# A change to a kernel

A Trainium2 kernel in raw Bass. Each change is traced through the code before it is run; then its result is given, and at the end why.

## The inputs

From the reference program:

~~~python
D_MODEL = 1024
BATCH = 1
SEQ = 256
DEPTH = 1
SSM_EXPAND = 2
SSM_D_INNER = SSM_EXPAND * D_MODEL
SSM_HEAD_DIM = 64
SSM_HEADS = SSM_D_INNER // SSM_HEAD_DIM
SSM_GROUPS = 4
SSM_STATE = 128
SSM_CONV = 4
SSM_CHUNK = 128
SSM_CONV_DIM = SSM_D_INNER + 2 * SSM_GROUPS * SSM_STATE
ATT_HEADS = 16
ATT_HEAD_DIM = 64
ATT_WIDTH = ATT_HEADS * ATT_HEAD_DIM
IDX_HEADS = 8
IDX_HEAD_DIM = 64
TOPK_MAX = 256
Q_BLOCK = 128
NEG_INF = -1e30
MEM_LEN = 256
X_HEADS = 4
X_HEAD_DIM = D_MODEL // X_HEADS
MOE_GROUPS = 4
MOE_EXPERTS_PER_GROUP = 8
MOE_EXPERTS = MOE_GROUPS * MOE_EXPERTS_PER_GROUP
MOE_TOPK = 2
MOE_HIDDEN = 512
EPS = 1e-6
IN_SPLIT_SIZES = (SSM_D_INNER, SSM_CONV_DIM, SSM_HEADS,
                  ATT_WIDTH, ATT_HEAD_DIM, ATT_HEAD_DIM,
                  IDX_HEADS * IDX_HEAD_DIM, IDX_HEAD_DIM, IDX_HEADS,
                  D_MODEL, D_MODEL)
D_IN_PROJ = sum(IN_SPLIT_SIZES)
kernel_name = "hybrid_ssd_dsa_hmoe_block"
~~~

The reference program's inputs, by name, type and shape:

~~~text
x: float32 [1, 256, 1024]
mem: float32 [1, 256, 1024]
norm_mix: float32 [1, 1024]
w_in: float32 [1, 1024, 8936]
conv_w: float32 [1, 3072, 4]
conv_b: float32 [1, 3072]
dt_bias: float32 [1, 32]
a_log: float32 [1, 32]
d_skip: float32 [1, 32]
ssm_norm: float32 [1, 2048]
w_ssm_out: float32 [1, 2048, 1024]
w_att_out: float32 [1, 1024, 1024]
w_mix_out: float32 [1, 1024, 1024]
norm_x: float32 [1, 1024]
norm_mem: float32 [1, 1024]
w_xq: float32 [1, 1024, 1024]
w_xkv: float32 [1, 1024, 2048]
w_xo: float32 [1, 1024, 1024]
norm_moe: float32 [1, 1024]
w_rg: float32 [1, 1024, 4]
b_rg: float32 [1, 4]
w_re: float32 [1, 1024, 32]
b_re: float32 [1, 32]
w_e_gate: float32 [1, 32, 1024, 512]
w_e_up: float32 [1, 32, 1024, 512]
w_e_down: float32 [1, 32, 512, 1024]
norm_final: float32 [1024]
~~~

## The kernel

This version passes the check below. Parts that the changes do not touch are left out, as marked.

~~~python
import concourse.bass as bass
from concourse import mybir
from contextlib import ExitStack
F32 = mybir.dt.float32
F32R = mybir.dt.float32r
I32 = mybir.dt.int32
ACT = mybir.ActivationFunctionType
ALU = mybir.AluOpType
AXX = mybir.AxisListType.X
P = 128
SEQ, D = 256, 1024
NT = SEQ // P
# ... lines 13 to 17 left out
X_HEADS = 4
EXPERTS, GROUPS, PER_GROUP, HID = 32, 4, 8, 512
CAP = 64
PAIRS = EXPERTS // 2
MAX_PASSES = SEQ // CAP
# ... lines 23 to 25 left out
RING = 5
# ... lines 27 to 34 left out
def hybrid_block(nc, x, mem, norm_mix, w_in, conv_w, conv_b, dt_bias, a_log, d_skip, ssm_norm,
# ... lines 36 to 38 left out
    with ctx:
# ... lines 40 to 44 left out
        KB = 1024
# ... lines 46 to 65 left out
        a_hi = place("a_hi", [P, 8, SEQ], "bc", F32R)
        qT = place("qT", [P, 8, SEQ], "q")
        a_lo = place("a_lo", [P, 8, SEQ], "q", F32R)
        xres = place("xres", [P, NT, D], "x")
# ... lines 70 to 90 left out
        comb_all = place("comb_all", [P, NT, MAX_PASSES * EXPERTS], "misc", skip=16 * KB)
# ... lines 92 to 100 left out
        st = sb("st", [P, 480])
# ... lines 102 to 109 left out
        vx = memn
# ... lines 111 to 123 left out
        pXT = flat_work[:, 2048:3072].rearrange("p (n w) -> p n w", n=2)
# ... lines 125 to 154 left out
        S = place("S", [P, NT, 4, CAP], "work", F32R)
# ... lines 156 to 159 left out
        bank = [ctx.enter_context(nc.psum_tensor(f"bank{i}", [P, 512], F32)) for i in range(8)]
# ... lines 161 to 178 left out
        ms_ready = sem("ms_ready")
        rstd_done = sem("rstd_done")
        xn_ready = sem("xn_ready")
# ... lines 182 to 202 left out
        r_ready, seg_ready, dec_ready, m_ready, y_ready, y_used = (
            sem(n) for n in ("r_ready", "seg_ready", "dec_ready", "m_ready", "y_ready", "y_used"))
        yg_ready, sq_ready, ssq_mm, ssq_rows = (sem(n) for n in ("yg_ready", "sq_ready", "ssq_mm", "ssq_rows"))
        y_hi_done, y_lo_done = sem("y_hi_done"), sem("y_lo_done")
        pv_lo, mix_ready, mix_hi, mix_lo, xo_lo = (
            sem(n) for n in ("pv_lo", "mix_ready", "mix_hi", "mix_lo", "xo_lo"))
        gn_ms, gn_rstd = sem("gn_ms"), sem("gn_rstd")
        xs_ready, xmx_ready, xexp_done, xpn_ready, xpt_ready, xpt_evac, xo_ready, xo_evac = (
            sem(n) for n in ("xs_ready", "xmx_ready", "xexp_done", "xpn_ready", "xpt_ready", "xpt_evac",
                             "xo_ready", "xo_evac"))
        rl_ready, rexp_in, rexp_done, rmask, rpos = (
            sem(n) for n in ("rl_ready", "rexp_in", "rexp_done", "rmask", "rpos"))
        counts_read, comb_ready = sem("counts_read"), sem("comb_ready")
        route_ready = sem("route_ready")
        m_sel, m_gath, m_xg, m_silu, m_h, m_tr, m_ht, m_ts, m_st, m_yhi, m_ylo, m_sc = (
            sem("moe_" + n) for n in ("selected", "gathered", "xg", "silu", "h", "transposed", "hT", "slots_turned", "slots_out",
                                      "y_hi", "y_lo", "scattered"))
        xn_hi_done, xn_lo_done = sem("xn_hi_done"), sem("xn_lo_done")
        group_used, down_left = sem("group_used"), sem("down_left")
        residual_in = sem("residual_in")
# ... lines 223 to 228 stand in the diff
            g = 6 * pair + off
            if g == 1:
                return MOE_RING, 16
            return turn_of(g) % MOE_RING, 16 * (turn_of(g) // MOE_RING + 1)
        def loop_place(j, o, off):
            g = turn_of(LOOPED) + 6 * o + off
# ... lines 235 to 237 left out
            return s, 16 * (past + each.index(6 * o + off) + 1) + 16 * len(each) * j
        steps = (["k", "ki", "tm"] + [f"qi{b}" for b in range(4)] + [f"bc{b}" for b in range(8)]
# ... lines 240 to 242 left out
                 + [f"vx{c}{i}" for c in range(2) for i in range(NT)] + [f"qx{b}" for b in range(8)]
                 + [f"xo{c}{i}" for c in range(2) for i in range(NT)])
        STEP = {s: n for n, s in enumerate(steps)}
        by_dve = [s[:2] in ("ao", "so", "mo", "xo") for s in steps]
# ... lines 247 to 250 left out
        def wait_evac(eng, name_or_n):
            n = STEP[name_or_n] if isinstance(name_or_n, str) else name_or_n
            if by_dve[n]:
                eng.wait_ge(evac_dve, sum(by_dve[:n + 1]))
            elif by_conv[n]:
                eng.wait_ge(conv_done, n - CONV_0 + 1)
            else:
                eng.wait_ge(evac_act, sum(by_act[:n + 1]))
# ... lines 259 to 306 left out
        def _(sp):
# ... lines 308 to 332 left out
            for i in range(NT):
                sp.dma_start(xres[:, i, :], x[0, P * i:P * i + P, :]).then_inc(x_in, 16)
            sp.dma_start(g_mix, norm_mix[0, :].rearrange("(p t) -> p t", t=KT)).then_inc(gmix_in, 16)
            for n, (name, src, k) in enumerate(units):
                if n >= RING:
                    wait_used(sp, n - RING)
                dst = raw_w[:, n % RING, 0:unit_len(n)].rearrange("p (t n) -> p t n", t=k)
                if n < len(PIECES):
                    for d0, s0, w in PIECES[n]:
                        sp.dma_start(dst[:, :, d0:d0 + w], cols(w_in, s0, w)).then_inc(landed[n], 16)
                else:
                    sp.dma_start(dst, src).then_inc(landed[n % RING], 16)
                if n == 2:
                    for dst, src in small_dmas:
                        sp.dma_start(dst, src).then_inc(prm_in, 16)
                if name == "ao3":
                    sp.wait_ge(y_ready, 16)
                    for i in range(NT):
                        sp.dma_start(memx[:, i, :], mem[0, P * i:P * i + P, :]).then_inc(mem_in, 16)
                if name == "so4":
                    sp.wait_ge(proj_ready, STEP["g15"] + 1)
                    for i in range(NT):
                        sp.dma_start(xres[:, i, :], x[0, P * i:P * i + P, :]).then_inc(x_in, 16)
# ... lines 356 to 358 left out
                if name == "vx00":
                    sp.wait_ge(mix_ready, 8)
                    first_load(2, 0)
                    first_load(2, 1)
                if name == "xo00":
                    first_load(3, 0)
            def over_ring(g, a, raw_slot=None, hi_slot=None):
# ... lines 366 to 372 stand in the diff
            over_ring(5, 1, hi_slot=2)
            over_ring(6, 0, raw_slot=0)
            over_ring(6, 1, raw_slot=1)
            over_ring(7, 0, raw_slot=2)
# ... lines 377 to 381 left out
            sp.wait_ge(rl_ready, 2)
            first_load(9, 0)
            sp.wait_ge(residual_in, 1)
            sp.wait_ge(xn_lo_done, NT)
            first_load(8, 1)
            for g in range(MOE_RING + 1, MOE_GROUPS):
                sp.wait_ge(group_used, 1 if g == MOE_RING + 1 else g - MOE_RING + 1)
                for a in range(2):
                    load_part(turn_of(g) % MOE_RING, a, 2 * (g // 6) + a, *load_of(g % 6), by_columns=g >= MOE_GROUPS - 2)
            sp.wait_ge(route_ready, 1)
            n_pass = sp.value_load(n_it[0:1, 1:2], min_val=1, max_val=MAX_PASSES)
            with sp.If(n_pass > 1):
                with sp.Fori(1, n_pass) as r:
                    with sp.Fori(0, PAIRS // 2) as j:
                        for m in range(12):
                            used = m - 9 if m >= 9 else m + 9 - 12 if m < 3 else m - 12
                            sp.wait_ge(group_used, MOE_GROUPS * r + 12 * j + used + 1)
                            for a in range(2):
                                load_part((turn_of(LOOPED) + m) % MOE_RING, a, 4 * j + 2 * (m // 6) + a, *load_of(m % 6),
                                          by_columns=m >= 10)
            for i in range(NT):
                sp.wait_ge(f_out, i + 1)
                sp.dma_start(out[0, P * i:P * i + P, :], outb[:, i, :]).then_inc(stored, 16)
            sp.wait_ge(stored, 16 * NT)
        @block.gpsimd
        def _(pool):
            chain = [0]
            def link(ins):
                chain[0] += 1
                ins.then_inc(pool_chain, 1)
                pool.wait_ge(pool_chain, chain[0])
# ... lines 413 to 415 left out
            nc.gpsimd.memset(st[:, 470:474], 0.0).then_inc(ident_ready, 1)
# ... lines 417 to 423 left out
            nc.gpsimd.memset(st[:, 475:476], 0.0).then_inc(consts, 1)
# ... lines 425 to 461 left out
            def gate_y(b):
                pool.wait_ge(y_used, b + 1)
# ... lines 464 to 482 left out
        def _(act):
            chain = [0]
            def link(ins):
                chain[0] += 1
                ins.then_inc(act_chain, 1)
                act.wait_ge(act_chain, chain[0])
# ... lines 489 to 500 left out
            def transposed_hi(dst):
                for i in range(NT):
                    for q in range(2):
                        g = group[0]
                        act.wait_ge(tr_gain, g + 1)
                        nc.scalar.activation(dst[:, 4 * q:4 * q + 4, P * i:P * i + P],
                                             tr_tmp[:, g % 2, :].rearrange("p (k t) -> p k t", k=4), ACT.Copy)\
                            .then_inc(tr_hi, 1)
                        group[0] += 1
            def norm_stats(n, src, junk_to, between=None):
                for i in range(NT):
                    last = nc.scalar.activation(junk_to[:, i, :], src[:, i, :], ACT.Square,
                                                accum_out=st[:, 4 * n + i:4 * n + i + 1])
                last.then_inc(ssq_done, 1)
                if between is not None:
                    split_hi_through(between)
                act.wait_ge(ms_ready, n + 1)
                nc.scalar.activation(st[:, 4 * n + 2:4 * n + 4], st[:, 4 * n + 2:4 * n + 4], ACT.Sqrt)\
                    .then_inc(rstd_done, 1)
            def warm_sqrt():
                nc.scalar.activation(st[:, 474:475], st[:, 470:471], ACT.Sqrt)
            def norm_stats_by_tile(prefix, n, junk_to):
                warm_sqrt()
                for c in range(2):
                    for i in range(NT):
                        wait_evac(act, f"{prefix}{c}{i}")
                        k = 140 + 4 * (n - 2) + 2 * i + c
                        last = nc.scalar.activation(junk_to[:, i, 512 * c:512 * c + 512],
                                                    xres[:, i, 512 * c:512 * c + 512], ACT.Square,
                                                    accum_out=st[:, k:k + 1])
# ... lines 531 to 540 stand in the diff
                    split_hi_through(UN[FIRST_STEP[name]] + 2)
                act.wait_ge(proj_ready, n + 1)
                src = bank[bank_no[n]][:, 0:SEQ] if src is None else src
                nc.scalar.activation(dst, src, ACT.Copy, scale=scale).then_inc(evac_act, 1)
# ... lines 545 to 547 left out
            norm_stats(0, xres, xn0)
# ... lines 549 to 557 left out
            nc.scalar.activation(st[:, 160:224], st[:, 160:224], ACT.Exp).then_inc(dt_exp, 1)
# ... lines 559 to 570 left out
            def conv_out(n):
                act.wait_ge(conv_done, n + 1)
                dst = bc[:, n, :] if n < 8 else ysT[:, n - 8, :]
                nc.scalar.activation(dst, cacc[:, n % 4, :], ACT.Silu).then_inc(conv_silu, 1)
# ... lines 575 to 584 left out
            for n, name in enumerate(xbc):
# ... lines 586 to 588 left out
                if n == 14:
                    act.wait_ge(acs_ready, 1)
                    nc.scalar.activation(acs_rows[:, :], bank[6][:, 128:384], ACT.Copy).then_inc(acs_hi, 1)
# ... lines 592 to 606 left out
            def values_hi(b):
                act.wait_ge(pv_ready, b + 1)
                nc.scalar.activation(a_hi[:, b, :], bank[6 + b % 2][:, 0:SEQ], ACT.Copy).then_inc(pv_evac, 1)
# ... lines 610 to 664 left out
            norm_stats(1, memx, memn, between=UN["ao2"] + 2)
            act.wait_ge(gn_ms, 1)
            nc.scalar.activation(rs_bc, rs_bc, ACT.Sqrt).then_inc(gn_rstd, 1)
            split_hi_through(UN["ao3"] + 2)
            transposed_hi(u_hi)
            for b in range(8):
                split_hi_through(UN[f"so{b}"] + 2)
                if b >= 1:
                    act.wait_ge(mix_ready, b)
                    nc.scalar.activation(a_hi[:, b - 1, :], mix_tmp[:, (b - 1) % 2, :], ACT.Copy).then_inc(mix_hi, 1)
            act.wait_ge(mix_ready, 8)
            nc.scalar.activation(a_hi[:, 7, :], mix_tmp[:, 1, :], ACT.Copy).then_inc(mix_hi, 1)
# ... lines 677 to 680 left out
            def mem_values(c):
                for i in range(NT):
                    n = STEP[f"vx{c}{i}"]
                    evac(f"vx{c}{i}", vx[:, i, 512 * c:512 * c + 512], src=bank[n % 2][:, :])
            mem_values(0)
            transposed_hi(a_hi)
# ... lines 687 to 692 stand in the diff
                    act.wait_ge(xmx_ready, n + 1)
                    if h >= 2:
                        act.wait_ge(xpt_ready, h - 1)
                    nc.scalar.activation(pX[:, 2 * (h % 2) + i, 0:256], bank[4 + i][:, 0:256], ACT.Exp,
# ... lines 697 to 710 stand in the diff
                act.wait_ge(rstd_done, 5 + i)
                nc.scalar.activation(xn_hi[:, i, :, :], xres[:, i, :].rearrange("p (c k) -> p k c", k=KT), ACT.Copy,
                                     scale=st[:, 14 + i:15 + i]).then_inc(xn_hi_done, 1)
            act.wait_ge(rexp_in, 1)
            nc.scalar.activation(rt[:, 80:88], rt[:, 80:88], ACT.Exp).then_inc(rexp_done, 1)
            act.wait_ge(rexp_in, 2)
            nc.scalar.activation(rt[:, 256:320], rt[:, 256:320], ACT.Exp).then_inc(rexp_done, 1)
            act.wait_ge(xpt_ready, X_HEADS)
            act.dma_start(gain_f, norm_final.rearrange("(o d) -> o d", o=1).to_broadcast([P, D]))\
                .then_inc(gainf_in, 16)
            def silu_and_y_hi(used, by_columns, left):
                act.wait_ge(group_used, used + 2)
                nc.scalar.activation(hs, bank[4][:, :], ACT.Silu).then_inc(m_silu, 1)
                for c in range(2):
                    if c == 1 or by_columns:
# ... lines 726 to 728 left out
                    nc.scalar.activation(y_pair_hi[:, c, :], bank[2 + c][:, :], ACT.Copy).then_inc(m_yhi, 1)
            for n in range(PAIRS - 2):
                silu_and_y_hi(6 * n, False, n + 1)
            act.wait_ge(route_ready, 1)
            n_more = act.value_load(n_it[0:1, 2:3], min_val=1, max_val=PAIRS // 2 * (MAX_PASSES - 1) + 1)
# ... lines 734 to 744 left out
            for i in range(NT):
                act.wait_ge(f_ms, i + 1)
                nc.scalar.activation(st[:, 136 + i:137 + i], st[:, 136 + i:137 + i], ACT.Sqrt).then_inc(f_rstd, 1)
        @block.vector
        def _(dve):
            chain = [0]
            def link(ins):
                chain[0] += 1
                ins.then_inc(dve_chain, 1)
                dve.wait_ge(dve_chain, chain[0])
            tt, ts_, stt = nc.vector.tensor_tensor, nc.vector.tensor_scalar, nc.vector.scalar_tensor_tensor
            group, split, split_groups = [0], [0], [0]
            def split_lo_through(n):
                while split[0] <= min(n, len(units) - 1):
# ... lines 759 to 762 left out
                    tt(lo_w[:, m % RING, 0:w], raw_w[:, m % RING, 0:w], hi_w[:, m % HI_RING, 0:w].bitcast(F32),
                       ALU.subtract).then_inc(lo_done, 1)
# ... lines 765 to 768 left out
            def norm_rows(n, src, dst):
# ... lines 770 to 772 left out
                nc.vector.reciprocal(st[:, c + 2:c + 4], st[:, c + 2:c + 4]).then_inc(ms_ready, 1)
                dve.wait_ge(rstd_done, n + 1)
                for i in range(NT):
                    ts_(dst[:, i, :], src[:, i, :], st[:, c + 2 + i:c + 3 + i], None, ALU.mult).then_inc(xn_ready, 1)
            def columns_of(i, gain, hiT, loT, tiles=1):
                def low(i, q, g):
                    dve.wait_ge(tr_hi, g + 1)
                    blk = (slice(None), slice(4 * q, 4 * q + 4), slice(P * i, P * i + P))
                    tt(loT[blk], tr_tmp[:, g % 2, :].rearrange("p (k t) -> p k t", k=4), hiT[blk].bitcast(F32),
                       ALU.subtract).then_inc(tr_evac, 1)
# ... lines 783 to 798 left out
            def rows_turned(c, i):
                g = group[0]
                dve.wait_ge(tr_ready, g + 1)
                nc.vector.tensor_copy(tT[:, 4 * c:4 * c + 4, P * i:P * i + P],
                                      bank[2 + g % 2][:, :].rearrange("p (k t) -> p k t", k=4)).then_inc(tr_evac, 1)
                group[0] += 1
# ... lines 805 to 826 left out
            stt(e1, dt, -2.0, r, ALU.mult, ALU.add).then_inc(dt_exp_in, 1)
# ... lines 828 to 845 left out
            for b in range(4):
# ... lines 847 to 858 left out
                nc.vector.tensor_copy(st[:, 472:473], st[:, 473:474]).then_inc(idx_used, 1)
# ... lines 860 to 868 left out
            def cb_out(g):
# ... lines 870 to 873 left out
                tt(cbm[:, g, 256:384], ps[:, 256:384], tri[:, :], ALU.mult).then_inc(cb_done, 1)
            def decay_biases():
# ... lines 876 to 880 left out
                tt(bias3[:, 1, :], bias3[:, 1, :], bias3[:, 0, :], ALU.add).then_inc(acs_done, 1)
# ... lines 882 to 902 left out
            for j in range(4):
# ... lines 904 to 907 left out
                if j == 1:
                    link(ts_(selm[:, :], isc[:, :], TAKEN, -1.0, ALU.is_equal, ALU.add))
                    stt(selm[:, :], selm[:, :], -NEG, caus[:, :], ALU.mult, ALU.add).then_inc(mask_ready, 1)
# ... lines 911 to 916 left out
            def softmax_in(b):
                dve.wait_ge(sc_ready, b + 1)
                c = 72 + 4 * (b % 2)
                for a in range(2):
# ... lines 921 to 924 left out
                    tt(pb, bank[4 + a][:, 0:384], albi[:, a, :], ALU.add).then_inc(sc_used, 1)
                dve.wait_ge(sc_used, 2 * b + 2)
                for a in range(2):
# ... lines 928 to 930 left out
                    last = nc.vector.tensor_reduce(out=st[:, c + 2 * a + 1:c + 2 * a + 2], in_=pb[:, 128:384],
                                                   axis=AXX, op=ALU.max, negate=True)
                last.then_inc(mx_ready, 1)
            def sums(b):
                c = 80 + 4 * (b % 2)
                dve.wait_ge(exp_done, b + 1)
                nc.vector.reciprocal(st[:, c + 16:c + 20], st[:, c:c + 4]).then_inc(rcp_ready, 1)
# ... lines 938 to 956 left out
            def y_out(b):
                dve.wait_ge(y_ready, b + 1)
                stt(ysT[:, b, :], ysT[:, b, :], dskip[:, b:b + 1], bank[6 + b % 2][:, 0:SEQ], ALU.mult, ALU.add)\
                    .then_inc(y_used, 1)
# ... lines 961 to 996 left out
            def att_gate(b):
# ... lines 998 to 1001 left out
                tt(gates[:, 8 + b, :], bank[n % 2][:, 0:SEQ], gates[:, 8 + b, :], ALU.mult).then_inc(evac_dve, 1)
            for b in range(8):
                att_gate(b)
                if b == 1:
                    dve.wait_ge(ssq_mm, 4)
                    nc.vector.tensor_copy(rs_bc, bank[2][:, 0:SEQ]).then_inc(ssq_rows, 1)
                if b == 2:
                    dve.wait_ge(ssq_mm, 5)
                    link(ts_(rs_bc, bank[2][:, SEQ:2 * SEQ], 1.0 / (32 * D_INNER), EPS, ALU.mult, ALU.add))
                    nc.vector.reciprocal(rs_bc, rs_bc).then_inc(gn_ms, 1)
# ... lines 1012 to 1019 left out
            for b in range(8):
                n = STEP[f"so{b}"]
                split_lo_through(UN[f"so{b}"] + 2)
                link(tt(gates[:, b, :], gates[:, b, :], rs_bc, ALU.mult))
# ... lines 1024 to 1029 left out
                tt(m, bank[n % 2][:, 0:SEQ], gates[:, b, :], ALU.mult).then_inc(evac_dve, 1)
                wait_evac(dve, n)
                tt(m, m, gates[:, 8 + b, :], ALU.add).then_inc(mix_ready, 1)
                dve.wait_ge(mix_hi, b + 1)
                tt(a_lo[:, b, :], m, a_hi[:, b, :].bitcast(F32), ALU.subtract).then_inc(mix_lo, 1)
            def residual_add(prefix, c, i):
                n = STEP[f"{prefix}{c}{i}"]
                dve.wait_ge(proj_ready, n + 1)
                d = xres[:, i, 512 * c:512 * c + 512]
                tt(d, bank[n % 2][:, :], d, ALU.add).then_inc(evac_dve, 1)
                split_lo_through(UN[f"{prefix}00"] + 3 + 2 * c + i)
            def inverse_mean_of_rows(nn, i):
                dve.wait_ge(ssq_done, 2 * nn - 1 + i)
                r, k = st[:, 4 * nn + 2 + i:4 * nn + 3 + i], 140 + 4 * (nn - 2) + 2 * i
                inverse_mean(r, st[:, k:k + 1], st[:, k + 1:k + 2]).then_inc(ms_ready, 1)
                return r
            def residual_and_norm(prefix, nn, dst):
                split_lo_through(UN[f"{prefix}00"] + 2)
# ... lines 1048 to 1058 stand in the diff
            residual_and_norm("mo", 2, xn1)
            split_lo_through(UN["vx10"])
            columns_of(0, g_x, a_hi, a_lo, NT)
            split_lo_through(UN["qx0"])
# ... lines 1063 to 1073 stand in the diff
                    dve.wait_ge(xs_ready, n + 1)
                    nc.vector.tensor_reduce(out=st[:, 104 + n:105 + n], in_=bank[4 + i][:, 0:256], axis=AXX,
                                            op=ALU.max, negate=True).then_inc(xmx_ready, 1)
                for i in range(NT):
                    n = NT * h + i
                    dve.wait_ge(xexp_done, n + 1)
                    link(nc.vector.reciprocal(st[:, 120 + n:121 + n], st[:, 112 + n:113 + n]))
                    pb = pX[:, 2 * (h % 2) + i, 0:256]
# ... lines 1082 to 1088 stand in the diff
                    cross_lo(h - 1)
            cross_lo(X_HEADS - 1)
            split_lo_through(UN["xo00"] + 2)
            residual_add("xo", 0, 0)
            residual_add("xo", 0, 1)
            for i in range(NT):
                rows_turned(0, i)
            residual_add("xo", 1, 0)
            inverse_mean_of_rows(3, 0)
            residual_add("xo", 1, 1)
            for i in range(NT):
                rows_turned(1, i)
            inverse_mean_of_rows(3, 1)
            iota_b = iota64[:, :].unsqueeze(1).to_broadcast([P, 4, CAP])
            def select(turn):
                for i in range(NT):
                    pc = pos_all[:, i, bass.ds(4 * turn, 4)].unsqueeze(2).to_broadcast([P, 4, CAP])
                    last = tt(S[:, i, :, :], iota_b, pc, ALU.is_equal)
                last.then_inc(m_sel, 1)
            def rows_lo(i):
                dve.wait_ge(xn_hi_done, i + 1)
                stt(xn_lo[:, i, :, :], xres[:, i, :].rearrange("p (c k) -> p k c", k=KT), st[:, 14 + i:15 + i],
                    xn_hi[:, i, :, :].bitcast(F32), ALU.mult, ALU.subtract).then_inc(xn_lo_done, 1)
            def per_tile(c0, n):
                return rt[:, c0:c0 + NT * n].rearrange("p (i n) -> p i n", i=NT)
            def over(v, n):
                return v.unsqueeze(2).to_broadcast([P, NT, n])
            L, gmx, tmp2, ge, oh_g = per_tile(0, 36), rt[:, 72:74], rt[:, 76:78], per_tile(80, 4), per_tile(88, 4)
            top8, first2, pen = per_tile(96, 8), per_tile(112, 8), per_tile(448, 4)
            em, em_left, e_exp, msk, cmb = (per_tile(128 + 64 * k, EXPERTS) for k in range(5))
            most, passes, scale2, sum2 = rt[:, 500:501], rt[:, 501:502], rt[:, 456:458], rt[:, 458:460]
            link(nc.vector.memset(first2, TAKEN))
            for i in range(NT):
                dve.wait_ge(rl_ready, i + 1)
                dve.wait_ge(rstd_done, 5 + i)
# ... lines 1124 to 1126 left out
            link(nc.vector.tensor_reduce(out=gmx, in_=glog, axis=AXX, op=ALU.max))
            link(tt(oh_g, glog, over(gmx, GROUPS), ALU.is_equal))
            link(tt(oh_g, oh_g, rev4.unsqueeze(1).to_broadcast([P, NT, GROUPS]), ALU.mult))
            link(nc.vector.tensor_reduce(out=tmp2, in_=oh_g, axis=AXX, op=ALU.max))
            link(tt(oh_g, oh_g, over(tmp2, GROUPS), ALU.is_equal))
            link(ts_(pen, oh_g, -1.0, -NEG, ALU.add, ALU.mult))
            link(tt(em.rearrange("p i (g e) -> p i g e", g=GROUPS),
                    L[:, :, 4:36].rearrange("p i (g e) -> p i g e", g=GROUPS),
                    pen.unsqueeze(3).to_broadcast([P, NT, GROUPS, PER_GROUP]), ALU.add))
# ... lines 1136 to 1143 left out
            ts_(msk, em_left, TAKEN, None, ALU.is_equal).then_inc(rmask, 1)
            tt(ge, glog, over(gmx, GROUPS), ALU.subtract).then_inc(rexp_in, 1)
            tt(e_exp, em, top8[:, :, 0:1].to_broadcast([P, NT, EXPERTS]), ALU.subtract).then_inc(rexp_in, 1)
            rows_lo(0)
            dve.wait_ge(rmask, 1)
            dve.wait_ge(rpos, 1)
            link(tt(pos_all[:, :, 0:EXPERTS], bank[5][:, 0:64].rearrange("p (i n) -> p i n", i=NT), msk, ALU.mult))
# ... lines 1151 to 1166 stand in the diff
                        ALU.add)
                nc.vector.memset(pos_all[:, :, MAX_PASSES * EXPERTS:], -1000.0)
                dve.wait_ge(counts_read, 1)
                link(ts_(passes, most, CAP + 0.5, 1.0, ALU.is_gt, ALU.add))
                for k in range(2, MAX_PASSES):
                    link(stt(passes, most, CAP * k + 0.5, passes, ALU.is_gt, ALU.add))
                ts_(n_it[:, 0:1], passes, float(PAIRS), None, ALU.mult)
                ts_(n_it[:, 2:3], passes, float(PAIRS // 2), float(1 - PAIRS // 2), ALU.mult, ALU.add)
                nc.vector.tensor_copy(n_it[:, 1:2], passes).then_inc(route_ready, 1)
            def gathered_out(turn, first_bank=(2, 3, 2, 3)):
                for q in range(4):
                    dve.wait_ge(m_gath, 4 * turn + q + 1)
                    gb = g_moe[:, 2 * q:2 * q + 2].unsqueeze(2).to_broadcast([P, 2, 4 * CAP])
                    tt(xg[:, 2 * q:2 * q + 2, :], bank[first_bank[q]][:, :].rearrange("p (k j) -> p k j", k=2), gb,
                       ALU.mult).then_inc(m_xg, 1)
            def slots_out(n, o, scattered=None):
                dve.wait_ge(m_ts, n + 1)
                if scattered is not None:
# ... lines 1185 to 1189 left out
            def pair_of_experts(n, o, scattered, used, left, next_turn=None, by_columns=False):
                slots_out(n, o, scattered)
                if next_turn is not None:
                    select(next_turn)
                dve.wait_ge(m_st, n + 1)
                dve.wait_ge(m_silu, n + 1)
                dve.wait_ge(group_used, used + 4)
                stt(hh, hs, slot_w[:, o:o + 1], bank[5][:, :], ALU.mult, ALU.mult).then_inc(m_h, 1)
                dve.wait_ge(m_tr, n + 1)
                nc.vector.tensor_copy(hT[:, :, :], bank[4][:, :].rearrange("p (k j) -> p k j", k=4)).then_inc(m_ht, 1)
                if next_turn is not None:
                    gathered_out(next_turn)
                for c in range(2):
                    if c == 1 or by_columns:
                        dve.wait_ge(group_used, used + 5 + c)
                    else:
# ... lines 1206 to 1212 stand in the diff
                                n // 2 + 1 if n % 2 == 1 and n < PAIRS - 3 else None)
                if n == 0:
                    dve.wait_ge(route_ready, 1)
            n_more = dve.value_load(n_it[0:1, 2:3], min_val=1, max_val=PAIRS // 2 * (MAX_PASSES - 1) + 1)
            with dve.Fori(0, n_more) as j:
                select(j + PAIRS // 2 - 1)
                gathered_out(j + PAIRS // 2 - 1, (4, 5, 4, 5))
                for o in range(2):
                    n = 2 * j + PAIRS - 2 + o
                    pair_of_experts(n, o, n - 1, 12 * j + LOOPED + 6 * o, j + PAIRS - 1, by_columns=o == 1)
            for i in range(NT):
                dve.wait_ge(f_ssq, i + 1)
                inverse_mean(st[:, 136 + i:137 + i], st[:, 128 + 2 * i:129 + 2 * i], st[:, 129 + 2 * i:130 + 2 * i])\
                    .then_inc(f_ms, 1)
            dve.wait_ge(gainf_in, 16)
            for i in range(NT):
                dve.wait_ge(f_rstd, i + 1)
                for c in range(2):
                    last = stt(outb[:, i, 512 * c:512 * c + 512], acc_bank[i][c][:, :], st[:, 136 + i:137 + i],
# ... lines 1232 to 1234 left out
        def _(pe):
            mm, tp = nc.tensor.matmul, nc.tensor.transpose
# ... lines 1237 to 1244 left out
            u_parts, m_parts, a_parts, y_parts = (u_hi, u_lo), (u_hi, m_lo), (a_hi, a_lo), (y_hi, y_lo)
            def transposes_of(xn, i, split=True):
                pe.wait_ge(xn_ready, group[0] // 2 + 1)
# ... lines 1248 to 1270 left out
            def tm_steps(prefix, c, act_parts, sem=None, halves=None, between=None):
                banks = {}
                for half in range(2):
                    w = use_unit(f"{prefix}{c}{half}")
                    if sem is not None:
                        pe.wait_ge(sem, halves[half])
                    if half == 1 and between is not None:
                        between()
                    for i in range(NT):
                        if half == 0:
                            banks[i] = bank_of(f"{prefix}{c}{i}")
                        for k in range(4):
                            last = product(banks[i][:, :], [x[:, 4 * half + k, P * i:P * i + P] for x in act_parts],
                                           [x[:, k, :] for x in w], half == 0 and k == 0, half == 1 and k == 3)
                        if half == 1:
                            last.then_inc(proj_ready, 1)
# ... lines 1287 to 1298 left out
            mm(bank[5][:, 0:16], sel2[:, :], drow[:, :], start=True, stop=True).then_inc(prm_tr, 1)
# ... lines 1300 to 1424 left out
            for b in range(16):
# ... lines 1426 to 1433 left out
                if b >= 2:
                    pe.wait_ge(y_used, b - 1)
# ... lines 1436 to 1444 left out
            for b in range(8):
# ... lines 1446 to 1450 left out
                if b == 2:
                    pe.wait_ge(ssq_rows, 1)
                    mm(bank[2][:, SEQ:2 * SEQ], ones[:, :], rs_bc, start=True, stop=True).then_inc(ssq_mm, 1)
# ... lines 1454 to 1469 left out
            tm_steps("vx", 0, m_parts)
            transposes(xn1)
            tm_steps("vx", 1, m_parts)
            pe.wait_ge(tr_evac, 12)
            for b in range(8):
                if b % 2 == 0:
                    w = use_unit(f"qx{b // 2}")
                fm_step(f"qx{b}", w, P * (b % 2), a_parts)
            wait_evac(pe, "qx7")
            def x_scores(h):
                for i in range(NT):
# ... lines 1481 to 1484 left out
                    for c in range(2):
                        last = mm(bank[4 + i][:, 0:256], qxT[:, 2 * h + c, P * i:P * i + P], kxT[:, 2 * h + c, :],
# ... lines 1487 to 1489 left out
            for h in range(X_HEADS):
                if h + 1 < X_HEADS:
# ... lines 1492 to 1494 left out
                    pe.wait_ge(xpt_evac, h)
                for m in range(2):
                    for i in range(NT):
                        last = tp(bank[2][:, 256 * m + P * i:256 * m + P * i + P],
# ... lines 1499 to 1514 stand in the diff
                pe.wait_ge(tr_evac, g - 1)
                for k in range(4):
                    last = tp(bank[2 + g % 2][:, P * k:P * k + P], xres[:, i, 512 * c + P * k:512 * c + P * k + P], ident[:, :])
                last.then_inc(tr_ready, 1)
                group[0] += 1
            def router_logits(c, i):
                pe.wait_ge(tr_evac, 13 + 2 * c + i)
                for k in range(4 * c, 4 * c + 4):
# ... lines 1523 to 1530 stand in the diff
            for c in range(2):
                for i in range(NT):
                    router_logits(c, i)
            def residual_sum(i, c):
                return mm(acc_bank[i][c][:, :], ident[:, :], xres[:, i, 512 * c:512 * c + 512], start=True,
# ... lines 1536 to 1540 left out
            mm(bank[5][:, 0:32], tri[:, :], m_t[:, 0, :], start=True, stop=True)
            mm(bank[5][:, 32:64], ones[:, :], m_t[:, 0, :], start=True, stop=False)
            mm(bank[5][:, 32:64], tri[:, :], m_t[:, 1, :], start=False, stop=True)
            mm(bank[5][:, 64:96], ones[:, :], m_t[:, 0, :], start=True, stop=False)
            mm(bank[5][:, 64:96], ones[:, :], m_t[:, 1, :], start=False, stop=True).then_inc(rpos, 1)
            residual_sum(1, 1).then_inc(residual_in, 1)
            def gather(turn, b0=2):
                pe.wait_ge(m_sel, turn + 1)
                for q in range(4):
                    if q >= 2:
                        pe.wait_ge(m_xg, 4 * turn + q - 1)
                    for k in (2 * q, 2 * q + 1):
                        for i in range(NT):
                            for part in (xn_hi, xn_lo):
                                last = mm(bank[b0 + q % 2][:, 256 * (k % 2):256 * (k % 2) + 256], part[:, i, k, :], S[:, i, :, :],
                                          start=(i == 0 and part is xn_hi), stop=(i == NT - 1 and part is xn_lo))
                    last.then_inc(m_gath, 1)
            def first_gather():
                pe.wait_ge(m_sel, 1)
                pe.wait_ge(xn_hi_done, NT)
                for part in (xn_hi, xn_lo):
                    if part is xn_lo:
                        pe.wait_ge(xn_lo_done, NT)
                    for q in range(4):
                        if part is xn_hi and q == 3:
# ... lines 1566 to 1572 stand in the diff
                            last.then_inc(m_gath, 1)
            def first_layer(ps, where, off, o, rows_at=None):
                for h in range(2):
                    s, landed_at = where(off + h)
# ... lines 1577 to 1584 stand in the diff
                                      w[:, k % (KT // 2), :], start=(k == 0), stop=(k == KT - 1))
                    last.then_inc(group_used, 1)
            def slots_turned(n, o):
                for i in range(NT):
                    tp(bank[2][:, P * i:P * i + P], S[:, i, 2 * o:2 * o + 2, :].bitcast(F32), ident[:, :])
                for i in range(NT):
                    last = mm(bank[2][:, 256:258], S[:, i, 2 * o:2 * o + 2, :].bitcast(F32), comb_all[:, i, bass.ds(2 * n, 2)],
                              start=(i == 0), stop=(i == NT - 1))
                last.then_inc(m_ts, 1)
            def scatter(o, i, cols=(0, 1)):
                for c in cols:
                    for y in (y_pair_hi, y_pair_lo):
                        last = mm(acc_bank[i][c][:, :], ST[o][:, i, :], y[:, c, :], start=False, stop=False,
                                  skip_group_check=True)
                return last
            def second_layer(where):
                for h in range(2):
# ... lines 1602 to 1604 left out
                    for c in range(2):
                        for k in (2 * h, 2 * h + 1):
                            for a in range(2):
                                w = moe_slot[s][a][:, :].rearrange("p (t n) -> p t n", t=2)
                                last = mm(bank[2 + c][64 * a:64 * a + 64, :], hT[:, k, CAP * a:CAP * a + CAP],
# ... lines 1610 to 1624 left out
            def pair_of_experts(n, o, where, rows_at=None, first=False, next_turn=None, by_columns=False):
                if not first:
                    pe.wait_ge(m_ht, n)
                first_layer(bank[4], where, GATE, o, rows_at)
                if first:
                    pe.wait_ge(comb_ready, 1)
                else:
                    pe.wait_ge(m_yhi, 2 * n)
                    pe.wait_ge(m_ylo, 2 * n)
                slots_turned(n, o)
                first_layer(bank[5], where, UP, o)
                if not first:
                    scatter(1 - o, 0)
                pe.wait_ge(m_h, n + 1)
                for k in range(4):
                    last = tp(bank[4][:, P * k:P * k + P], hh[:, k::4], ident[:, :])
                last.then_inc(m_tr, 1)
                if not first:
                    scatter(1 - o, 1).then_inc(m_sc, 1)
                pe.wait_ge(m_st, n + 1)
                if next_turn is not None:
                    gather(next_turn)
                    pe.wait_ge(m_xg, 4 * next_turn + 4)
                pe.wait_ge(m_ht, n + 1)
                if by_columns:
                    second_layer_by_columns(where)
# ... lines 1651 to 1659 stand in the diff
            with pe.Fori(0, n_more) as j:
                gather(j + PAIRS // 2 - 1, 4)
                for o in range(2):
                    pair_of_experts(2 * j + PAIRS - 2 + o, o, lambda off: loop_place(j, o, off),
                                    rows_at=4 * j + 4 * (PAIRS // 2 - 1) if o == 0 else None, by_columns=o == 1)
            for c in range(2):
                pe.wait_ge(m_yhi, 4 * n_more + 2 * PAIRS - 5 + c)
                pe.wait_ge(m_ylo, 4 * n_more + 2 * PAIRS - 5 + c)
                for i in range(NT):
                    scatter(1, i, (c,)).then_inc(moe_done, 1)
_INS = ["x", "mem", "norm_mix", "w_in", "conv_w", "conv_b", "dt_bias", "a_log", "d_skip", "ssm_norm",
        "w_ssm_out", "w_att_out", "w_mix_out", "norm_x", "norm_mem", "w_xq", "w_xkv", "w_xo", "norm_moe",
# ... lines 1672 to 1690 left out
~~~

## The check

Each version is built for the chip and then run in the instruction-level simulator with its race detector on. The run must end, and the outputs must be finite and agree with the reference within bounds. A version can fail by a data race, a semaphore race, a deadlock, NaN or inf, wrong values, a read of memory that it has not written, or a refusal by the build. The simulator fills memory that was never written with NaN and refuses most reads of bytes that still belong to an earlier tile.

## Change 1, to the kernel above

~~~diff
--- before.py
+++ after.py
@@ -223,6 +223,7 @@
         moe_done, f_ssq, f_ms, f_rstd, f_out, stored = (
             sem(n) for n in ("moe_done", "f_ssq", "f_ms", "f_rstd", "f_out", "stored"))
         GATE, UP, DOWN = 0, 2, 4
+        FIRST_ROWS = (4, 2, 3, 5)
         def turn_of(g):
             return g if g == 0 else g - 1
         def ring_place(pair, off):
@@ -366,7 +367,7 @@
                 wait_used(sp, max(n for n in range(len(units)) if raw_slot == n % RING or hi_slot == n % HI_RING))
                 first_load(g, a)
             over_ring(3, 1, raw_slot=3)
-            sp.wait_ge(xo_ready, 2 * X_HEADS)
+            sp.wait_ge(xo_ready, X_HEADS)
             first_load(4, 0)
             first_load(4, 1)
             over_ring(5, 0, raw_slot=4)
@@ -531,10 +532,10 @@
                         if c == 1:
                             last.then_inc(ssq_done, 1)
                         split_hi_through(UN[f"{prefix}00"] + 3 + 2 * c + i)
-                        if c == 1:
-                            act.wait_ge(ms_ready, 2 * n - 1 + i)
-                            r = st[:, 4 * n + 2 + i:4 * n + 3 + i]
-                            nc.scalar.activation(r, r, ACT.Sqrt).then_inc(rstd_done, 1)
+                for i in range(NT):
+                    act.wait_ge(ms_ready, 2 * n - 1 + i)
+                    r = st[:, 4 * n + 2 + i:4 * n + 3 + i]
+                    nc.scalar.activation(r, r, ACT.Sqrt).then_inc(rstd_done, 1)
             def evac(name, dst, scale=1.0, src=None):
                 n = STEP[name]
                 if name in FIRST_STEP:
@@ -687,6 +688,10 @@
             mem_values(1)
             for b in range(8):
                 evac(f"qx{b}", qxT[:, b, :], scale=(D // X_HEADS) ** -0.5)
+            def cross_hi(h):
+                act.wait_ge(xo_ready, h + 1)
+                nc.scalar.activation(a_hi[:, 2 * h:2 * h + 2, :], bank[6 + h % 2][:, :].rearrange("p (c t) -> p c t", c=2),
+                                     ACT.Copy).then_inc(xo_evac, 1)
             for h in range(X_HEADS):
                 for i in range(NT):
                     n = NT * h + i
@@ -697,14 +702,8 @@
                                          bias=st[:, 104 + n:105 + n],
                                          accum_out=st[:, 112 + n:113 + n]).then_inc(xexp_done, 1)
                 if h >= 1:
-                    for c in range(2):
-                        act.wait_ge(xo_ready, 2 * (h - 1) + c + 1)
-                        nc.scalar.activation(a_hi[:, 2 * (h - 1) + c, :], bank[6 + c][:, 0:SEQ], ACT.Copy)\
-                            .then_inc(xo_evac, 1)
-            for c in range(2):
-                act.wait_ge(xo_ready, 2 * (X_HEADS - 1) + c + 1)
-                nc.scalar.activation(a_hi[:, 2 * (X_HEADS - 1) + c, :], bank[6 + c][:, 0:SEQ], ACT.Copy)\
-                    .then_inc(xo_evac, 1)
+                    cross_hi(h - 1)
+            cross_hi(X_HEADS - 1)
             split_hi_through(UN["xo00"] + 2)
             norm_stats_by_tile("xo", 3, xn2)
             for i in range(NT):
@@ -1048,11 +1047,11 @@
                 for c in range(2):
                     for i in range(NT):
                         residual_add(prefix, c, i)
-                        if c == 1:
-                            wait_evac(dve, f"{prefix}{c}{i}")
-                            r = inverse_mean_of_rows(nn, i)
-                            dve.wait_ge(rstd_done, 2 * nn - 1 + i)
-                            ts_(dst[:, i, :], xres[:, i, :], r, None, ALU.mult).then_inc(xn_ready, 1)
+                for i in range(NT):
+                    wait_evac(dve, f"{prefix}1{i}")
+                    r = inverse_mean_of_rows(nn, i)
+                    dve.wait_ge(rstd_done, 2 * nn - 1 + i)
+                    ts_(dst[:, i, :], xres[:, i, :], r, None, ALU.mult).then_inc(xn_ready, 1)
             for j in range(4):
                 split_lo_through(UN[f"kx{j}"] + 2)
             dve.wait_ge(x_in, 64)
@@ -1063,11 +1062,9 @@
             for j in range(4):
                 split_lo_through(UN[f"qx{j}"] + 2)
             def cross_lo(h):
-                for c in range(2):
-                    b = 2 * h + c
-                    dve.wait_ge(xo_evac, b + 1)
-                    tt(a_lo[:, b, :], bank[6 + c][:, 0:SEQ], a_hi[:, b, :].bitcast(F32), ALU.subtract)\
-                        .then_inc(xo_lo, 1)
+                dve.wait_ge(xo_evac, h + 1)
+                tt(a_lo[:, 2 * h:2 * h + 2, :], bank[6 + h % 2][:, :].rearrange("p (c t) -> p c t", c=2),
+                   a_hi[:, 2 * h:2 * h + 2, :].bitcast(F32), ALU.subtract).then_inc(xo_lo, 1)
             for h in range(X_HEADS):
                 for i in range(NT):
                     n = NT * h + i
@@ -1082,7 +1079,7 @@
                     ts_(pb, pb, st[:, 120 + n:121 + n], None, ALU.mult).then_inc(xpn_ready, 1)
                 dve.wait_ge(xpt_ready, h + 1)
                 if h >= 1:
-                    dve.wait_ge(xo_ready, 2 * h)
+                    dve.wait_ge(xo_ready, h)
                 nc.vector.tensor_copy(pXT[:, 0, 0:256], bank[2][:, 0:256])
                 nc.vector.tensor_copy(pXT[:, 1, 0:256], bank[2][:, 256:512]).then_inc(xpt_evac, 1)
                 if h >= 1:
@@ -1151,16 +1148,17 @@
             select(0)
             nc.vector.tensor_reduce(out=most, in_=bank[5][:, 64:96], axis=AXX, op=ALU.max).then_inc(counts_read, 1)
             rows_lo(1)
-            dve.wait_ge(rexp_done, 2)
-            link(nc.vector.tensor_reduce(out=tmp2, in_=ge, axis=AXX, op=ALU.add))
-            link(tt(cmb, e_exp, msk, ALU.mult))
-            link(nc.vector.tensor_reduce(out=sum2, in_=cmb, axis=AXX, op=ALU.add))
-            link(tt(scale2, sum2, tmp2, ALU.mult))
-            link(nc.vector.reciprocal(scale2, scale2))
-            link(tt(cmb, cmb, over(scale2, EXPERTS), ALU.mult))
-            for k in range(MAX_PASSES):
-                last = nc.vector.tensor_copy(comb_all[:, :, EXPERTS * k:EXPERTS * k + EXPERTS], cmb)
-            last.then_inc(comb_ready, 1)
+            def combine_weights():
+                dve.wait_ge(rexp_done, 2)
+                link(nc.vector.tensor_reduce(out=tmp2, in_=ge, axis=AXX, op=ALU.add))
+                link(tt(cmb, e_exp, msk, ALU.mult))
+                link(nc.vector.tensor_reduce(out=sum2, in_=cmb, axis=AXX, op=ALU.add))
+                link(tt(scale2, sum2, tmp2, ALU.mult))
+                link(nc.vector.reciprocal(scale2, scale2))
+                link(tt(cmb, cmb, over(scale2, EXPERTS), ALU.mult))
+                for k in range(MAX_PASSES):
+                    last = nc.vector.tensor_copy(comb_all[:, :, EXPERTS * k:EXPERTS * k + EXPERTS], cmb)
+                last.then_inc(comb_ready, 1)
             def later_passes():
                 for k in range(1, MAX_PASSES):
                     ts_(pos_all[:, :, EXPERTS * k:EXPERTS * k + EXPERTS], pos_all[:, :, 0:EXPERTS], -1.0 * CAP * k, None,
@@ -1206,7 +1204,8 @@
                         dve.wait_ge(down_left, left)
                     dve.wait_ge(m_yhi, 2 * n + 1 + c)
                     tt(y_pair_lo[:, c, :], bank[2 + c][:, :], y_pair_hi[:, c, :].bitcast(F32), ALU.subtract).then_inc(m_ylo, 1)
-            gathered_out(0, (2, 3, 4, 5))
+            gathered_out(0, FIRST_ROWS)
+            combine_weights()
             later_passes()
             for n in range(PAIRS - 2):
                 pair_of_experts(n, n % 2, n - 1 if n >= 2 else None, 6 * n, n + 1,
@@ -1499,16 +1498,16 @@
                                   pX[:, 2 * (h % 2) + i, P * m:P * m + P], ident[:, :])
                 last.then_inc(xpt_ready, 1)
                 pe.wait_ge(xpt_evac, h + 1)
+                if h == 0:
+                    pe.wait_ge(y_used, 16)
+                elif h >= 2:
+                    pe.wait_ge(xo_lo, h - 1)
                 for c in range(2):
-                    if h == 0:
-                        pe.wait_ge(y_used, 16)
-                    else:
-                        pe.wait_ge(xo_lo, 2 * (h - 1) + c + 1)
                     for m in range(2):
                         f0 = 256 * h + P * c
-                        last = mm(bank[6 + c][:, 0:SEQ], vx[:, m, f0:f0 + P], pXT[:, m, 0:256],
+                        last = mm(bank[6 + h % 2][:, 256 * c:256 * c + 256], vx[:, m, f0:f0 + P], pXT[:, m, 0:256],
                                   start=(m == 0), stop=(m == 1))
-                    last.then_inc(xo_ready, 1)
+                last.then_inc(xo_ready, 1)
             def rows_turned(c, i):
                 g = group[0]
                 wait_evac(pe, f"xo{c}{i}")
@@ -1523,8 +1522,8 @@
                     last = mm(bank[4 + i][:, 0:36], tT[:, k, P * i:P * i + P], wr[:, k, :], start=(k == 0), stop=(k == KT - 1))
                 if c == 1:
                     last.then_inc(rl_ready, 1)
-            tm_steps("xo", 0, a_parts, xo_lo, (4, 8))
-            tm_steps("xo", 1, a_parts, xo_lo, (4, 8), between=lambda: [rows_turned(0, i) for i in range(NT)])
+            tm_steps("xo", 0, a_parts, xo_lo, (2, 4))
+            tm_steps("xo", 1, a_parts, xo_lo, (2, 4), between=lambda: [rows_turned(0, i) for i in range(NT)])
             pe.wait_ge(xexp_done, 8)
             for i in range(NT):
                 rows_turned(1, i)
@@ -1566,7 +1565,7 @@
                             pe.wait_ge(counts_read, 1)
                         for k in (2 * q, 2 * q + 1):
                             for i in range(NT):
-                                last = mm(bank[2 + q][:, 256 * (k % 2):256 * (k % 2) + 256], part[:, i, k, :], S[:, i, :, :],
+                                last = mm(bank[FIRST_ROWS[q]][:, 256 * (k % 2):256 * (k % 2) + 256], part[:, i, k, :], S[:, i, :, :],
                                           start=(part is xn_hi and k % 2 == 0 and i == 0),
                                           stop=(part is xn_lo and k % 2 == 1 and i == NT - 1), skip_group_check=True)
                         if part is xn_lo:
@@ -1577,8 +1576,8 @@
                     for a in range(2):
                         pe.wait_ge(moe_landed[s][a], landed_at)
                     for k in range(KT // 2 * h, KT // 2 * h + KT // 2):
-                        if rows_at is not None and k in (0, 6):
-                            pe.wait_ge(m_xg, rows_at + (3 if k == 0 else 4))
+                        if rows_at is not None and k % 2 == 0:
+                            pe.wait_ge(m_xg, rows_at + k // 2 + 1)
                         for a in range(2):
                             w = moe_slot[s][a][:, :].rearrange("p (t n) -> p t n", t=KT // 2)
                             last = mm(ps[64 * a:64 * a + 64, :], xg[:, k, P * o + CAP * a:P * o + CAP * a + CAP],
@@ -1651,9 +1650,8 @@
                 else:
                     second_layer(where)
             first_gather()
-            pe.wait_ge(m_xg, 4)
             for n in range(PAIRS - 2):
-                pair_of_experts(n, n % 2, lambda off: ring_place(n, off), first=n == 0,
+                pair_of_experts(n, n % 2, lambda off: ring_place(n, off), rows_at=0 if n == 0 else None, first=n == 0,
                                 next_turn=n // 2 + 1 if n % 2 == 1 and n < PAIRS - 3 else None)
             pe.wait_ge(route_ready, 1)
             n_more = pe.value_load(n_it[0:1, 2:3], min_val=1, max_val=PAIRS // 2 * (MAX_PASSES - 1) + 1)
~~~

### Trace

1. Hunks in order.
 - Constant: adds `FIRST_ROWS = (4, 2, 3, 5)`, the PSUM banks of the first gather.
 - sp: `xo_ready` threshold goes from `2 * X_HEADS` = 8 to 4 before `first_load(4, 0)`.
 - act, `norm_stats_by_tile`: the Sqrt steps leave the (c, i) loop for a loop after it; `ms_ready`, `rstd_done`, `st`.
 - act, `cross_hi`: one copy per head of a whole bank 6 + h%2 into two blocks of `a_hi`; `xo_ready`, `xo_evac` count heads.
 - dve, `residual_and_norm`: statistics and scaling move after all four residual adds.
 - dve, `cross_lo`: one subtract per head from bank 6 + h%2; `xo_evac`, `xo_lo`.
 - dve: `pXT` reuse wait becomes `xo_ready >= h`.
 - dve: routing weights become `combine_weights()`, called after `gathered_out(0, FIRST_ROWS)`.
 - pe: cross-attention values go to halves of bank 6 + h%2, with new waits.
 - pe: `tm_steps("xo", ...)` halves become (2, 4).
 - pe: `first_gather` uses `FIRST_ROWS[q]`.
 - pe, `first_layer`: waits on `m_xg` at every even k, threshold `rows_at + k // 2 + 1`.
 - pe: `pe.wait_ge(m_xg, 4)` goes, and pair 0 gets `rows_at=0`.

2. sp wait. `xo_ready` now rises once per head, after the c = 1 matmuls. TensorE matmuls complete in program order by the Trainium skill's page on TensorE, so count h+1 covers both c. The old 8 and the new 4 both mean that all heads have been multiplied. Closed.

3. Norm order, "mo", nn = 2. DVE runs adds (0,0), (0,1), (1,0), (1,1), then waits `ssq_done >= 3` and `>= 4`. ACT runs squares after each `evac_dve`, incrementing `ssq_done` at c = 1, i = 0 and 1, then waits `ms_ready >= 3` and `>= 4`, giving `rstd_done` 3 and 4. Can these block each other? ACT's squares and splits need only the adds and `split_lo_through` of the same indices, which DVE does inside `residual_add` before its first statistics wait. The slot-use conditions of the split helper are partly left out, but nothing printed makes PE's next units wait for the normalised rows: `tm_steps("vx", 0, m_parts)` precedes `transposes(xn1)`. ACT's junk writes to `xn1` all precede the Sqrt that DVE waits for. For "xo", DVE calls `inverse_mean_of_rows(3, 0)` between adds (1,0) and (1,1). It needs square (1,0), which ACT issues after add (1,0) only. DVE goes on to add (1,1) without waiting for a Sqrt. No cycle.

4. Cross attention on PE. h = 0 writes bank 6 after `y_used >= 16`; h = 1 writes bank 7 under the same earlier wait. h = 2 writes bank 6 after `xo_lo >= 1`, which is `cross_lo(0)`, the last reader of bank 6; it in turn follows `xo_evac >= 1`, ACT's read. h = 3 waits `xo_lo >= 2`, `cross_lo(1)`, bank 7. Two groups share a bank: c = 0 runs start and stop before c = 1 starts. The PSUM page says a start clears bits, not data, so columns 0:256 keep their finished sum. Closed.

5. ACT and DVE copies. `bank[6 + h % 2][:, :]` viewed as (2, 256) matches `a_hi[:, 2h:2h+2, :]`, SEQ = 256. DVE waits `xo_evac >= h+1`, so the two readers never touch the bank together. Each DVE subtract has one PSUM input. `a_hi` as the qx operand was last read before `wait_evac(pe, "qx7")`, which precedes every `xo_ready`. `pXT` at head h is overwritten after `xo_ready >= h`, the end of head h-1. `tm_steps` half 0 reads blocks 0..3, heads 0 and 1, `xo_lo >= 2`; half 1 needs 4. Closed.

6. First gather. q = 0..3 go to banks 4, 2, 3, 5. Bank 4 held router logits; they are used through `L` and the linked chain before `select(0)` increments `m_sel`, and PE waits `m_sel >= 1`. The exact logit copy is left out, but its results feed `glog` before that point. Bank 5 still has `counts_read` for q == 3. DVE's `gathered_out(0, FIRST_ROWS)` reads the same banks in the same order. Closed.

7. Pair 0. The gate layer writes bank 4. At k = 0 PE waits `m_xg >= 1`, which is DVE's read of q = 0 in bank 4, so the overwrite is ordered. k = 2, 4, 6 wait for 2, 3, 4, matching `xg[:, 2q:2q+2]`. `slots_turned` writes bank 2 and the up layer bank 5 after `m_xg >= 4`. The removed wait is covered.

8. `combine_weights` later. DVE's `gathered_out` needs `m_gath` from `first_gather`, which needs `counts_read`, `xn_hi_done` and `xn_lo_done`; none comes from `comb_ready`. PE waits `comb_ready` only after the gate layer, whose `m_xg` thresholds DVE meets before it. No cycle, and `comb_all` is written before `slots_turned` reads it.

9. `first_layer` has another user: the dynamic loop, `rows_at=4 * j + 4 * (PAIRS // 2 - 1) if o == 0`. With PAIRS = 16 and j = 0, turn = 7 and rows_at = 28. There the gather is `gather(j + PAIRS // 2 - 1, 4)`, with `bank[b0 + q % 2]`: banks 4, 5, 4, 5. DVE reads with `(4, 5, 4, 5)`, giving `m_xg` 29, 30, 31, 32. The gate layer writes `bank[4]`. Does its first write follow the DVE read of q = 2, also bank 4?

10. PE by hand: q = 0 to bank 4; q = 1 to bank 5; wait `m_xg >= 29`; q = 2 to bank 4, `m_gath` 31; wait `m_xg >= 30`; q = 3 to bank 5, `m_gath` 32. Then `pair_of_experts(14, 0, ...)`: wait `m_ht >= 14` (pair 13, long past for DVE, which did it before this gather's reads), `moe_landed` waits on weights, then k = 0: new threshold 28 + 0 + 1 = 29, already met. The k = 0 matmuls have `start=(k == 0)` and overwrite bank 4.

11. DVE at that time: q = 2 waits `m_gath >= 31` and reads all of bank 4 into `xg[:, 4:6]`, then increments `m_xg` to 31. PE waits for 31 only at k = 4. The matmuls at k = 0..3 write bank 4 with nothing after this read. The former threshold at k = 0 was `rows_at + 3` = 31, exactly the bank 4 release. Could the weights' arrival order it? `moe_landed` comes from DMAs gated on `group_used` and slots; no printed line ties it to `m_xg` 31. Could the q = 3 matmuls order it? They wait for `m_xg >= 30`, the q = 1 read, only. The access pair stays unordered.

12. Is the loop reached? `n_more` has `min_val=1`, and `passes` is at least 1, so n_it = 8·1 − 7 = 1. Every run makes trip j = 0. The PSUM page also warns that a TensorE write and a VectorE read in one bank × quadrant collide, and that guarding must be by bank.

13. Weighing. Cross attention, norms and the first gather close. The one fault is the loop's gate layer writing bank 4 (k = 0..3) unordered with DVE's `tensor_tensor` read of gather part q = 2 in bank 4. It lies on the path of every run, and the race detector would meet it before any output is compared. Wrong values are only a consequence if the overwrite comes early. Forecast: a data race on PSUM bank 4.

Verdict before the run: it fails with a data race (chance of passing: 4 in 100).

### Result

The version failed with a data race.

~~~text
PsumBankConflict: PSUM bank conflict (core 0): PE WRITE(bank4) and the earlier DVE READ(bank4) both use PSUM bank 4, partitions 0-31, and nothing orders them: the earlier instruction is DVE instruction #780 and engine PE is only synchronized with DVE instructions through #779.
Prior Instruction I-3502 : DVE TensorTensor wait:S[moe_gathered]>=R[DVE_tmp_3499] out=[dt.float32@xg_101_set+1024:[[2048, 128], [1, 512]]] in=[dt.float32@bank4_set:[[512, 128], [1, 512]], dt.float32@prm_set+164:[[448, 128], [1, 2], [0, 256]]] op=AluOpType.mult  update:S[moe_xg]++1
Current Instruction I-8850 :  PE Matmult wait:S[moe_xg]>=R[PE_tmp_8847] out=[dt.float32@bank4_set:[[512, 64], [1, 512]]] in=[dt.float32@moe2_0_70_set:[[2048, 128], [1, 512]], dt.float32@xg_101_set:[[2048, 128], [1, 64]]] start_tensor_calc=True stop_tensor_calc=False tile_size=(128, 64) tile_position=(0, 0) 
~~~

## Trying a fix

Steps 9 to 11 found it: I-3502 writes `xg` from element 1024, which is q = 2, and I-8850 is the loop's k = 0 gate matmul, released by the new `k // 2 + 1` threshold. The loop alone must wait for `rows_at + 3`; pair 0's bank 4 holds only q = 0.

~~~diff
--- before.py
+++ after.py
@@ -1658,4 +1658,5 @@
             with pe.Fori(0, n_more) as j:
                 gather(j + PAIRS // 2 - 1, 4)
+                pe.wait_ge(m_xg, 4 * j + 4 * (PAIRS // 2 - 1) + 3)
                 for o in range(2):
                     pair_of_experts(2 * j + PAIRS - 2 + o, o, lambda off: loop_place(j, o, off),
~~~

The wait for 31 at j = 0 puts every loop gate write to bank 4 after the q = 2 read. The k = 6 wait for 32 still orders q = 3's read of bank 5 before the up layer. DVE reaches both counts from `m_gath` alone, so no cycle arises. Pair 0 keeps its finer waits. What remains is a fault hidden behind this one, in left-out lines or in values not yet compared; a pass is likely. Chance of passing: 88 in 100.

The patched version passed the check.

The pass confirms the cause: a wait for 31 before the loop's gate layer removes the conflict, though the patched version was not run on a chip. It cures the fault with the order that the kernel had before the change: the layer's waits at k = 0, 2 and 4 become redundant, and pair 0 keeps its staging. In the forecast, "from `m_gath` alone" is too narrow: DVE also finishes the preceding pair's waits in `pair_of_experts` first.

## Why change 1 failed

The deciding rule is the Trainium skill's PSUM page: guard by bank × quadrant. It says a TensorE write meeting a VectorE access there raises an error and gives wrong data. Before the change, the threshold `rows_at + 3` at k = 0 served both as operand wait and as release of bank 4. On a chip the run could end with that error and wrong data whenever the two overlap; it was not run there.

The trace in hindsight. The forecast before the run was right, and by the reported cause. Steps 9 to 11 decided it, and they hold. Step 12 correctly shows that trip j = 0 always runs, but its "guarding must be by bank" is too strict: the rule is by bank × quadrant, and by bank is its simple form. Step 3 rests in part on left-out lines, the split helper and the call that fixes the junk buffer for "mo"; step 6 rests on the left-out logit copy. The patched version keeps the regrouped norms, the per-head cross attention, the `FIRST_ROWS` gather and the moved `combine_weights`, so in the simulator those doubts close.

To carry over. When a shared helper's staged waits are retuned for one caller's bank order, recompute for every other caller both uses of each threshold: the operand being ready, and the last access by another engine to the PSUM bank × quadrants that this caller writes.
